# A change to a kernel

A Trainium2 kernel in Tile. Each change is traced through the code before it is run; then its result is given, and at the end why.

## The inputs

From the reference program:

~~~python
D_MODEL = 2048
BATCH = 1
SEQ = 256
DEPTH = 1
SGU_GROUPS = 8
SGU_WIDTH = 1024
SGU_GROUP_DIM = SGU_WIDTH // SGU_GROUPS
CHUNK = 128
DIFF_HEADS = 8
DIFF_HEAD_DIM = 64
DIFF_V_DIM = 2 * DIFF_HEAD_DIM
DIFF_QK_WIDTH = DIFF_HEADS * 2 * DIFF_HEAD_DIM
DIFF_WIDTH = DIFF_HEADS * DIFF_V_DIM
Q_BLOCK = 128
N_BRANCHES = 2
IN_COLS = 2 * SGU_WIDTH + 2 * DIFF_QK_WIDTH + DIFF_WIDTH + N_BRANCHES * D_MODEL
N_GROUPS = 4
EXPERTS_PER_GROUP = 4
N_EXPERTS = N_GROUPS * EXPERTS_PER_GROUP
EXPERT_FF = 512
TOP_K_IN_GROUP = 2
RMS_EPS = 1e-6
LN_EPS = 1e-5
kernel_name = "hybrid_sgu_diffattn_hmoe_encoder"
_drawn_inputs = setup_inputs
def setup_inputs(seed: int = 0) -> dict:
    key = jax.random.key(seed)
    ks = jax.random.split(key, 24)
    f32 = jnp.float32
    def nrm(k, shape, scale):
        return jax.random.normal(k, shape, f32) * scale
    L, D = DEPTH, D_MODEL
    return {
        "x": nrm(ks[0], (BATCH, SEQ, D), 1.0),
        "norm1_g": 1.0 + nrm(ks[1], (L, D), 0.02),
        "w_in": nrm(ks[2], (L, D, IN_COLS), D ** -0.5),
        "b_gate": nrm(ks[3], (L, N_BRANCHES, D), 0.02),
        "sgu_ln_g": 1.0 + nrm(ks[4], (L, SGU_WIDTH), 0.02),
        "sgu_ln_b": nrm(ks[5], (L, SGU_WIDTH), 0.02),
        "sgu_w": nrm(ks[6], (L, SGU_GROUPS, CHUNK, CHUNK), CHUNK ** -0.5),
        "sgu_b": 1.0 + nrm(ks[7], (L, SGU_GROUPS, CHUNK), 0.02),
        "lam_q1": nrm(ks[8], (L, DIFF_HEAD_DIM), 0.1),
        "lam_k1": nrm(ks[9], (L, DIFF_HEAD_DIM), 0.1),
        "lam_q2": nrm(ks[10], (L, DIFF_HEAD_DIM), 0.1),
        "lam_k2": nrm(ks[11], (L, DIFF_HEAD_DIM), 0.1),
        "diff_norm_g": 1.0 + nrm(ks[12], (L, DIFF_V_DIM), 0.02),
        "w_proj_a": nrm(ks[13], (L, SGU_WIDTH, D), SGU_WIDTH ** -0.5),
        "w_proj_b": nrm(ks[14], (L, DIFF_WIDTH, D), DIFF_WIDTH ** -0.5),
        "w_out": nrm(ks[15], (L, D, D), D ** -0.5),
        "norm2_g": 1.0 + nrm(ks[16], (L, D), 0.02),
        "router_g_w": nrm(ks[17], (L, D, N_GROUPS), D ** -0.5),
        "router_g_b": nrm(ks[18], (L, N_GROUPS), 0.01),
        "router_e_w": nrm(ks[19], (L, D, N_EXPERTS), D ** -0.5),
        "router_e_b": nrm(ks[20], (L, N_EXPERTS), 0.01),
        "w1": nrm(ks[21], (L, N_EXPERTS, D, EXPERT_FF), D ** -0.5),
        "w3": nrm(ks[22], (L, N_EXPERTS, D, EXPERT_FF), D ** -0.5),
        "w2": nrm(ks[23], (L, N_EXPERTS, EXPERT_FF, D), EXPERT_FF ** -0.5),
        "final_g": 1.0 + nrm(jax.random.fold_in(key, 99), (D,), 0.02),
    }
def setup_inputs(seed=0):
    import zlib
    import numpy as np
    out = dict(_drawn_inputs(seed))
    spreads = {}
    factors = {'b_gate': 5.726,
     'sgu_ln_g': 25.725,
     'sgu_ln_b': 25.371,
     'sgu_b': 23.414,
     'lam_k1': 12.298,
     'lam_q2': 4.567,
     'diff_norm_g': 24.237,
     'router_g_b': 23.279,
     'router_e_b': 42.534,
     'final_g': 8.104,
     'norm2_g': 8.0}
    for name, (base, spread) in spreads.items():
        noise = np.random.default_rng([zlib.crc32(name.encode()), seed]).standard_normal(out[name].shape)
        drawn = base * np.exp(spread * noise) if base else spread * noise
        out[name] = __import__('jax').numpy.asarray(drawn.astype(out[name].dtype))
    for name, factor in factors.items():
        out[name] = (out[name] * factor).astype(out[name].dtype)
    return out
~~~

## The kernel

This version passes the check below. Parts that the changes do not touch are left out, as marked.

~~~python
import math
from collections import deque
from contextlib import ExitStack
import concourse.bass as bass
import concourse.tile as tile
from concourse import mybir
from concourse._compat import with_exitstack
F32 = mybir.dt.float32
F32R = mybir.dt.float32r
BF16 = mybir.dt.bfloat16
I32 = mybir.dt.int32
AF = mybir.ActivationFunctionType
OP = mybir.AluOpType
AX = mybir.AxisListType.X
D = 2048
S = 256
NK = D // 128
HEADS = 8
NG = 4
# ... lines 20 to 28 stand in the diff
    def take(self, dtype=F32, oldest=False):
        i = self.idle.popleft() if oldest else self.idle.pop()
        self.count += 1
        t = self.pool.tile([128, 2048], dtype, name=f"slot{i}_{self.count}", tag=f"slot{i}")
        return t, i
    def give(self, *slots):
# ... lines 35 to 68 stand in the diff
    slots = Slots(slot_pool, N_SLOTS)
    def acc(name="acc"):
        return psum.tile([128, 1024], F32, name=name, tag="acc", bufs=2)
    def bank(name="bank"):
        return psum.tile([128, 512], F32, name=name, tag="bank", bufs=4)
    def wk(dtype=F32, name="wk"):
        return work.tile([128, 512], dtype, name=name, tag="wk")
    def small(shape, name, dtype=F32, bufs=2):
        return tiny.tile(shape, dtype, name=name, bufs=bufs)
    def rows(ap, n, parts=128):
# ... lines 79 to 93 stand in the diff
    for g in order:
        add(w_in[g])
    for n in range(4):
        add(pa[n])
        add(pb[n])
# ... lines 99 to 109 stand in the diff
        n = math.prod(shape)
        v = early[0][:, at[0]:at[0] + n]
        at[0] += n
        names = "abcd"[:len(shape)]
# ... lines 114 to 126 stand in the diff
    GP.memset(mhalf, -0.5)
    eps = consts.tile([128, 1], F32, name="eps")
    V.memset(eps, 1e-6)
    ones = early_tile((128,))
    V.memset(ones, 1.0)
    ident = consts.tile([128, 128], F32, name="ident")
    jp = early_tile((128,))
    GP.iota(jp, pattern=[[1, 128]], base=0, channel_multiplier=-1, allow_small_or_imprecise_dtypes=True)
    V.tensor_scalar(ident, jp, 0.0, None, op0=OP.is_equal)
    for t in range(2):
        GP.iota(dist[:, t], pattern=[[-1, S]], base=t * 128, channel_multiplier=1,
                allow_small_or_imprecise_dtypes=True)
# ... lines 139 to 176 stand in the diff
                    for j in range(4):
# ... lines 178 to 188 stand in the diff
                    for t in range(2):
                        PE.matmul(ps[:, t * 512:(t + 1) * 512], v[:, t * 128:(t + 1) * 128], w,
# ... lines 191 to 205 stand in the diff
            V.tensor_scalar(vb[:, t, i * 512:(i + 1) * 512], ps[:, t], rcol[:, t:t + 1], None, op0=OP.mult)
    bTh, bTl = None, None
    def head(h):
        p = []
        mx, z = small([128, 2, 2], "mx"), small([128, 2, 2], "z")
        for m in range(2):
            ps = bank("scores").rearrange("p (t k) -> p t k", t=2)
            r = slice(m * 64, m * 64 + 64)
            for t in range(2):
                PE.matmul(ps[:, t], qT[r, h, t * 128:(t + 1) * 128], kT[r, h], start=t == 0, stop=t == 1,
                          skip_group_check=True)
            s = wk(name=f"s{m}").rearrange("p (t k) -> p t k", t=2)
            V.scalar_tensor_tensor(s, dist, -8.0 * 2.0 ** -(h + 1), ps, op0=OP.mult, op1=OP.add)
            V.tensor_reduce(mx[:, m], s, axis=AX, op=OP.max)
            V.tensor_scalar(mx[:, m], mx[:, m], -0.125, None, op0=OP.mult)
            for t in range(2):
                SC.activation(s[:, t], s[:, t], AF.Exp, scale=0.125, bias=mx[:, m, t:t + 1],
                              accum_out=z[:, m, t:t + 1])
            p.append(s)
        V.reciprocal(z, z)
        V.tensor_scalar(z[:, 1], z[:, 1], nlam, None, op0=OP.mult)
        wT = bank("wT").rearrange("p (k q) -> p k q", k=2)
        for t in range(2):
            V.tensor_scalar(p[0][:, t], p[0][:, t], z[:, 0, t:t + 1], None, op0=OP.mult)
            V.scalar_tensor_tensor(p[0][:, t], p[1][:, t], z[:, 1, t:t + 1], p[0][:, t], op0=OP.mult, op1=OP.add)
# ... lines 231 to 238 left out
    def head_norm(h):
        o = qT[:, h:h + 2]
        sq = wk(name="osq")
        SC.activation(sq.rearrange("p (h q) -> p h q", h=2), o, AF.Square)
        ms = bank("ms")
        PE.matmul(ms, ones, sq, start=True, stop=True)
        SC.activation(sq, ms, AF.Sqrt, scale=1.0 / 128, bias=eps)
# ... lines 246 to 248 left out
    def gelu_v(i):
        ps = z_toks()
# ... lines 251 to 256 left out
    def layer_norm():
        for t in range(2):
# ... lines 259 to 264 left out
            V.tensor_tensor(vg[:, t], vg[:, t], lnp[:, 0], op=OP.mult)
            V.tensor_tensor(vg[:, t], vg[:, t], lnp[:, 1], op=OP.add)
    def spatial(g):
        ps = bank("mixed").rearrange("p (g n t) -> p g n t", g=2, n=2)
        for j in range(2):
            for n in range(2):
                PE.matmul(ps[:, j, n], vg[:, n, (g + j) * 128:(g + j + 1) * 128], sw[:, g + j],
                          start=j == 0 and n == 0, stop=j == 1 and n == 1, skip_group_check=True)
        m = wk(name="m").rearrange("p (g n t) -> p g n t", g=2, n=2)
        V.tensor_tensor(m, ps, sb[:, g:g + 2, None, :].to_broadcast([128, 2, 2, 128]), op=OP.add)
        m2 = m.rearrange("p g n t -> p g (n t)")
# ... lines 276 to 292 stand in the diff
        V.memset(earlier[:, i, :i], 1.0)
    V.scalar_tensor_tensor(dist, dist, -1.0, dist, op0=OP.mult, op1=OP.max)
    dg8 = consts.tile([128, 1], F32, name="dg8")
    V.tensor_scalar(dg8, dg, 1.0 - LAM_INIT, None, op0=OP.mult)
    lv = early_tile((4, 64))
    GP.dma_start(lv, rows(A["lam"], 256).rearrange("p (i n) -> p i n", i=4))
    nlam = consts.tile([128, 1], F32, name="nlam")
    ld = consts.tile([128, 2], F32, name="ld")
    lsc = early_tile((64,))
    for i in range(2):
        V.scalar_tensor_tensor(lsc, lv[:, 2 * i], 1.0, lv[:, 2 * i + 1], op0=OP.mult, op1=OP.mult,
                               accum_out=ld[:, i:i + 1])
    SC.activation(ld, ld, AF.Exp)
    V.tensor_scalar(nlam, ld[:, 0:1], ld[:, 1:2], LAM_INIT, op0=OP.subtract, op1=OP.add)
    V.tensor_scalar(nlam, nlam, -1.0, None, op0=OP.mult)
    evac_qk(kT, 0)
    evac_vb(0)
    bhs, bls = slots.take(F32R), slots.take(F32R)
    bh, bl = view(bhs, 8), view(bls, 8)
    vs, us = slots.take(), slots.take()
    vg, uT = view(vs, 2), view(us, 8)
    vst = early_tile((2, 2, 6))
    evac_qk(qT, 1)
    head(0)
    evac_qk(kT, 1)
    head(1)
    evac_vb(1)
    head(2)
    lns, sgs = slots.take(), slots.take()
    lnp = view(lns, 2)
    GP.dma_start(lnp[:, 0], rows(A["sgu_ln_g"], 1024))
    GP.dma_start(lnp[:, 1], rows(A["sgu_ln_b"], 1024))
    sw = sgs[0][:, :1024].rearrange("p (g t) -> p g t", g=8)
    sb = sgs[0][:, 1024:].rearrange("p (g t) -> p g t", g=8)
    GP.dma_start(sw, A["sgu_w"])
    GP.dma_start(sb, rows(A["sgu_b"], 1024).rearrange("p (g t) -> p g t", g=8))
    gelu_v(0)
    head(3)
    gelu_v(1)
    layer_norm()
    slots.give(lns)
    head(4)
    gelu_u(0)
# ... lines 336 to 339 left out
    slots.give(ks, vbs)
    ahs, als = slots.take(F32R), slots.take(F32R)
    ah, al = view(ahs, 8), view(als, 8)
    gates = [[], []]
    def gate(i, b):
        ps = z_cols()
        g = view(gates[b][i // 2], 8)[:, i % 2 * 4:i % 2 * 4 + 4]
        V.tensor_tensor(g, ps, rb4, op=OP.mult)
# ... lines 348 to 365 left out
    mhs, mls = [slots.take(F32R) for _ in range(2)], [slots.take(F32R) for _ in range(2)]
    mh, ml = [view(s, 8) for s in mhs], [view(s, 8) for s in mls]
    for n in range(4):
        ga, gb = (view(gates[b][n // 2], 8)[:, n % 2 * 4:n % 2 * 4 + 4] for b in range(2))
        pa_ps = cols_group([ah], [al], 8, 2)
        V.tensor_tensor(ga, pa_ps, ga, op=OP.mult)
        pb_ps = cols_group([bh], [bl], 8, 2)
        V.tensor_tensor(gb, pb_ps, gb, op=OP.mult)
        V.tensor_tensor(ga, ga, gb, op=OP.add)
        r = slice(n % 2 * 4, n % 2 * 4 + 4)
        split(mh[n // 2][:, r], ml[n // 2][:, r], ga)
# ... lines 377 to 408 stand in the diff
    rsqrt(r2, r2)
    late_used = [0]
    def routed(shape):
        return early_tile(shape, late_used)
    L = routed((2, NG + NE))
    for t in range(2):
        V.scalar_tensor_tensor(L[:, t], lg[:, t * 20:(t + 1) * 20], r2[:, t:t + 1], rbias, op0=OP.mult, op1=OP.add)
    NF = NG + 1
# ... lines 417 to 421 left out
    V.tensor_tensor(more, lj, li, op=OP.is_gt)
    V.tensor_tensor(same, lj, li, op=OP.is_equal)
    V.tensor_tensor(same, same, earlier[:, None, :, :].to_broadcast([128, 2 * NF, 4, 4]), op=OP.mult)
    V.tensor_tensor(more, more, same, op=OP.add)
    V.tensor_reduce(b4, more, axis=AX, op=OP.add)
    goh = routed((2, NG))
    V.tensor_scalar(goh, beat[:, :, 0], 0.0, None, op0=OP.is_equal)
    gohb = goh[:, :, :, None].to_broadcast([128, 2, NG, 4])
    sel = consts.tile([128, 2, NG, 4], BF16, name="sel")
    V.scalar_tensor_tensor(sel, beat[:, :, 1:], 1.5, gohb, op0=OP.is_lt, op1=OP.mult)
    sel = sel.rearrange("p t g e -> p t (g e)")
    rk = bank("rank")
    for i, (o, m, t) in enumerate(((0, before, 0), (16, before, 1), (16, all1, 0), (32, all1, 0), (32, all1, 1))):
# ... lines 435 to 447 stand in the diff
    V.tensor_tensor(e4, L4, mx4[:, :, None].to_broadcast([128, 2 * NF, 4]), op=OP.subtract)
    SC.activation(e4, e4, AF.Exp)
    gw = routed((2, NG))
    V.tensor_reduce(z4[:, :, 0], ex[:, :, 0], axis=AX, op=OP.add)
    V.tensor_tensor(gw, ex[:, :, 0], goh, op=OP.mult)
    V.scalar_tensor_tensor(ex[:, :, 1:], beat[:, :, 1:], 1.5, ex[:, :, 1:], op0=OP.is_lt, op1=OP.mult)
    V.tensor_reduce(z4[:, :, 1:], ex[:, :, 1:], axis=AX, op=OP.add)
# ... lines 455 to 550 stand in the diff
    rf = consts.tile([128, 2], F32, name="rf")
    def last_norm(n):
        c = slice(n * 512, (n + 1) * 512)
        for t in range(2):
            SC.activation(zf[t][:, c], xf[t][:, c], AF.Square, accum_out=sf[:, t, n:n + 1])
            V.tensor_tensor(zf[t][:, c], xf[t][:, c], gf[:, c], op=OP.mult)
    def last_scale():
        V.tensor_reduce(rf, sf, axis=AX, op=OP.add)
        V.tensor_scalar(rf, rf, 1.0 / D, 1e-6, op0=OP.mult, op1=OP.add)
# ... lines 560 to 638 stand in the diff
        rest()
        for n in range(4):
            last_norm(n)
        last_scale()
    for i in range(2):
        c = slice(i * 1024, (i + 1) * 1024)
        V.tensor_scalar(zf[0][:, c], zf[0][:, c], rf[:, 0:1], None, op0=OP.mult)
        SC.activation(zf[1][:, c], zf[1][:, c], AF.Copy, scale=rf[:, 1:2])
        for t in range(2):
            nc.sync.dma_start(out[0, t * 128:(t + 1) * 128, c], zf[t][:, c])
def layout(inputs):
    import numpy as np
    a = {k: np.asarray(v) for k, v in inputs.items()}
    c = np.ascontiguousarray
    cols = lambda w: c(w.reshape(-1, 4, 128, w.shape[1] // 512, 512).transpose(3, 0, 2, 1, 4))
    col = lambda v: c(v.reshape(-1, 128).T)
    r = np.concatenate([a["router_g_w"][0], a["router_e_w"][0]], axis=1)
# ... lines 656 to 662 stand in the diff
        "sgu_ln_b": c(a["sgu_ln_b"][0]),
        "sgu_w": c(a["sgu_w"][0].transpose(2, 0, 1)),
        "sgu_b": c(a["sgu_b"][0].reshape(-1)),
        "lam": np.concatenate([a[n][0] for n in ("lam_q1", "lam_k1", "lam_q2", "lam_k2")]),
        "w_proj_a": cols(a["w_proj_a"][0]),
        "w_proj_b": cols(a["w_proj_b"][0]),
        "w_out": cols(a["w_out"][0]),
# ... lines 670 to 678 stand in the diff
    import concourse.bacc as _bacc
    from concourse.bass_utils import run_bass_kernel_spmd as _run
    nc = _bacc.Bacc("TRN2", target_bir_lowering=False, num_devices=1)
    arrays, aps = {}, {}
    for name, a in layout(inputs).items():
        arrays[f"in_{name}_dram"] = a
        aps[name] = nc.dram_tensor(f"in_{name}_dram", a.shape, mybir.dt.from_np(a.dtype), kind="ExternalInput").ap()
    out = nc.dram_tensor("out_0_dram", (1, S, D), F32, kind="ExternalOutput").ap()
    with tile.TileContext(nc, schedule_with_timeline_sim=True) as tc:
# ... lines 688 to 690 left out
~~~

## The check

Each version is built for the chip and then run in the instruction-level simulator with its race detector on. The run must end, and the outputs must be finite and agree with the reference within bounds. A version can fail by a data race, a semaphore race, a deadlock, NaN or inf, wrong values, a read of memory that it has not written, or a refusal by the build. The simulator fills memory that was never written with NaN and refuses most reads of bytes that still belong to an earlier tile. Tile gives a tile its slot at its first write; tiles of one tag take their slots in the order in which the code first writes them, while other ready work may be reordered; a deadlock over slots is found when the kernel is built.

## Change 1, to the kernel above

~~~diff
--- before.py
+++ after.py
@@ -20,9 +20,7 @@
 NE = 16
 CAP = 64
 LAM_INIT = 0.8 - 0.6
-WHOLE_1 = (5,)
-WHOLE_2 = (5, 11)
-N_SLOTS = 20
+N_SLOTS = 26
 class Slots:
     def __init__(self, pool, n):
         self.pool, self.idle, self.count = pool, deque(range(n)), 0
@@ -35,34 +33,44 @@
         for s in slots:
             self.idle.append(s[1])
 class Stream:
-    def __init__(self, nc, slots, blocks, his, los):
-        self.nc, self.slots, self.his, self.los = nc, slots, his, los
+    def __init__(self, nc, slots, blocks):
+        self.nc, self.slots = nc, slots
         self.blocks = iter(blocks)
-    def parts(self, step=2, whole=False):
+        self.his, self.los = ([slots.take(F32R) for _ in range(2)] for _ in range(2))
+        self.turn = 0
+    def whole(self):
+        s = self.slots.take(oldest=True)
+        self.nc.sync.dma_start(s[0], next(self.blocks))
+        self.slots.give(s)
+        return s[0]
+    def parts(self, ahead=None):
         nc = self.nc
         s = self.slots.take(oldest=True)
-        nc.sync.dma_start(s[0], next(self.blocks))
-        raw = s[0].rearrange("p (k n) -> p k n", k=4)
+        block = next(self.blocks)
+        if ahead is None:
+            nc.sync.dma_start(s[0], block)
         self.slots.give(s)
-        if whole:
-            return [(k, (raw[:, k],)) for k in range(4)]
         out = []
-        for k0 in range(0, 4, step):
-            hi = self.his.tile([128, step, 512], F32R, name="hi")
-            lo = self.los.tile([128, step, 512], F32R, name="lo")
-            nc.scalar.copy(hi, raw[:, k0:k0 + step])
-            nc.vector.tensor_tensor(lo, raw[:, k0:k0 + step], hi.bitcast(F32), op=OP.subtract)
-            for k in range(step):
-                out.append((k0 + k, (hi[:, k], lo[:, k])))
+        for k in (0, 2):
+            c = slice(k * 512, k * 512 + 1024)
+            if ahead is not None:
+                ahead(k)
+                nc.sync.dma_start(s[0][:, c], block[:, c])
+            t, c2 = self.turn // 2 % 2, self.turn % 2 * 1024
+            self.turn += 1
+            hi, lo = (ring[t][0][:, c2:c2 + 1024] for ring in (self.his, self.los))
+            nc.scalar.copy(hi, s[0][:, c])
+            nc.vector.tensor_tensor(lo, s[0][:, c], hi.bitcast(F32), op=OP.subtract)
+            out += [(k + i, hi[:, i * 512:i * 512 + 512], lo[:, i * 512:i * 512 + 512]) for i in range(2)]
         return out
+    def done_with_parts(self):
+        self.slots.give(*self.his, *self.los)
 @with_exitstack
 def encoder(ctx, tc, A, out, stop=None):
     nc = tc.nc
     V, SC, PE, GP = nc.vector, nc.scalar, nc.tensor, nc.gpsimd
     consts = ctx.enter_context(tc.tile_pool(name="consts", bufs=1))
     slot_pool = ctx.enter_context(tc.tile_pool(name="slots", bufs=1))
-    his = ctx.enter_context(tc.tile_pool(name="his", bufs=4))
-    los = ctx.enter_context(tc.tile_pool(name="los", bufs=4))
     work = ctx.enter_context(tc.tile_pool(name="work", bufs=4))
     tiny = ctx.enter_context(tc.tile_pool(name="tiny", bufs=4))
     psum = ctx.enter_context(tc.tile_pool(name="psum", bufs=2, space=bass.MemoryType.PSUM))
@@ -79,15 +87,16 @@
         return bass.AP(tensor=ap.tensor, offset=ap.offset, ap=[[0, parts], [1, n]])
     def rsqrt(dst, src):
         GP.tensor_tensor(dst, src, mhalf[:, 0:1].to_broadcast(list(src.shape)), op=OP.pow)
-    def like(a, b):
-        return a if a.dtype == b.dtype else a.bitcast(b.dtype)
     def split(hi, lo, src):
         SC.copy(hi, src)
         V.tensor_tensor(lo, src, hi.bitcast(F32), op=OP.subtract)
-    w_in, pa, pb, w_out, w1, w3, w2 = (A[n] for n in ("w_in", "w_proj_a", "w_proj_b", "w_out", "w1", "w3", "w2"))
+    w_in, pa, pb, w_out, w13, w2 = (A[n] for n in ("w_in", "w_proj_a", "w_proj_b", "w_out", "w13", "w2"))
     blocks = []
+    def flat(ap):
+        names = "abcd"[:len(ap.shape) - 1]
+        return ap.rearrange(f"p {' '.join(names)} -> p ({' '.join(names)})")
     def add(ap):
-        blocks.extend(ap[i].rearrange("p k n -> p (k n)") for i in range(ap.shape[0]))
+        blocks.extend(flat(ap[i]) for i in range(ap.shape[0]))
     order = [4, 6, 8, 5, 7, 9, 2, 3, 0, 1]
     for i in range(4):
         order += [10 + i, 14 + i]
@@ -99,11 +108,11 @@
     for n in range(4):
         add(w_out[n])
     for e in range(NE):
-        for b in range(4):
-            blocks.extend(w[e, b].rearrange("p k n -> p (k n)") for w in (w1, w3))
+        add(w13[e // 2, e % 2])
     for n in range(4):
-        add(w2[n])
-    stream = Stream(nc, slots, blocks, his, los)
+        for p in range(NE // 2):
+            add(w2[n, p])
+    stream = Stream(nc, slots, blocks)
     early = slots.take()
     early_used = [0]
     def early_tile(shape, at=early_used):
@@ -114,13 +123,11 @@
         return v if len(shape) == 1 else v.rearrange(f"p ({' '.join(names)}) -> p {' '.join(names)}",
                                                      **dict(zip(names, shape)))
     dist = early_tile((2, S))
-    columns = early_tile((3 * NK + 1,))
+    columns = early_tile((4 * NK + 1,))
     nc.sync.dma_start(columns, A["columns"])
     xT = [slots.take(), slots.take()]
-    for i in range(4):
-        c = slice(i % 2 * 1024, i % 2 * 1024 + 1024)
-        nc.sync.dma_start(xT[i // 2][0][:, c], A["xT"].rearrange("p k t -> p (k t)")[:, i * 1024:(i + 1) * 1024])
-    g1, bg, dg = columns[:, :NK], columns[:, NK:3 * NK], columns[:, 3 * NK:]
+    g1, bg, dg = columns[:, :NK], columns[:, 2 * NK:4 * NK], columns[:, 4 * NK:]
+    g2 = consts.tile([128, NK], F32, name="g2")
     hTh = [slots.take(F32R), slots.take(F32R)]
     hTl = [slots.take(F32R), slots.take(F32R)]
     mhalf = consts.tile([128, 1], F32, name="mhalf")
@@ -139,38 +146,39 @@
     xv = [t[0].rearrange("p (k t) -> p k t", k=8) for t in xT]
     hh = [t[0].rearrange("p (k t) -> p k t", k=8) for t in hTh]
     hl = [t[0].rearrange("p (k t) -> p k t", k=8) for t in hTl]
-    ssq = bank("ssq")
-    for c in range(8):
-        sq = wk(name="sq")
-        xs = xv[c // 4][:, c % 4 * 2:c % 4 * 2 + 2]
-        sqv = sq.rearrange("p (k t) -> p k t", k=2)
-        if c % 2:
-            V.tensor_tensor(sqv, xs, xs, op=OP.mult)
-        else:
-            SC.activation(sqv, xs, AF.Square)
-        PE.matmul(ssq, ones, sq, start=c == 0, stop=c == 7)
-        for k in range(2):
-            i, kk = divmod(c * 2 + k, 8)
-            g = g1[:, c * 2 + k:c * 2 + k + 1]
-            SC.activation(hh[i][:, kk], xv[i][:, kk], AF.Copy, scale=g)
-            V.scalar_tensor_tensor(hl[i][:, kk], xv[i][:, kk], g, hh[i][:, kk].bitcast(F32),
-                                   op0=OP.mult, op1=OP.subtract)
-    slots.give(*xT)
     rb = early_tile((S,))
     rcol = consts.tile([128, 2], F32, name="rcol")
-    SC.copy(rb, ssq[:, :S])
-    V.tensor_tensor(rb, rb, ssq[:, S:], op=OP.add)
-    SC.activation(rb, rb, AF.Sqrt, scale=1.0 / D, bias=eps)
-    V.reciprocal(rb, rb)
-    rp = bank("rp")
-    for t in range(2):
-        PE.matmul(rp[:, t:t + 1], rb[0:1, t * 128:(t + 1) * 128], ones[0:1, 0:1], start=t == 0, stop=t == 1,
-                  skip_group_check=True)
-    V.tensor_copy(rcol, rp[:, :2])
-    def cols_group(xh, xl, nk, n_blocks):
+    def x_in(c):
+        half = xT[c // 4][0][:, c % 4 * 512:c % 4 * 512 + 512]
+        nc.sync.dma_start(half, A["xT"].rearrange("p k t -> p (k t)")[:, c * 512:(c + 1) * 512])
+        for k in range(2 * c, 2 * c + 2):
+            i, kk = divmod(k, 8)
+            SC.activation(hh[i][:, kk], xv[i][:, kk], AF.Copy, scale=g1[:, k:k + 1])
+            V.scalar_tensor_tensor(hl[i][:, kk], xv[i][:, kk], g1[:, k:k + 1], hh[i][:, kk].bitcast(F32),
+                                   op0=OP.mult, op1=OP.subtract)
+    def x_norm():
+        total = xT[0][0][:, :512]
+        for c in range(8):
+            sq = xT[c // 4][0][:, c % 4 * 512:c % 4 * 512 + 512]
+            SC.activation(sq, sq, AF.Square)
+            if c:
+                V.tensor_tensor(total, total, sq, op=OP.add)
+        ssq = bank("ssq")
+        PE.matmul(ssq, ones, total, start=True, stop=True)
+        slots.give(*xT)
+        SC.copy(rb, ssq[:, :S])
+        V.tensor_tensor(rb, rb, ssq[:, S:], op=OP.add)
+        SC.activation(rb, rb, AF.Sqrt, scale=1.0 / D, bias=eps)
+        V.reciprocal(rb, rb)
+        rp = bank("rp")
+        for t in range(2):
+            PE.matmul(rp[:, t:t + 1], rb[0:1, t * 128:(t + 1) * 128], ones[0:1, 0:1], start=t == 0, stop=t == 1,
+                      skip_group_check=True)
+        V.tensor_copy(rcol, rp[:, :2])
+    def cols_group(xh, xl, nk, n_blocks, first_of_all=False):
         ps = acc()
         for b in range(n_blocks):
-            for k, (wh, wl) in stream.parts():
+            for k, wh, wl in stream.parts(ahead=(lambda k: x_in(2 * b + k // 2)) if first_of_all else None):
                 kk = b * 4 + k
                 a, al = xh[kk // 8][:, kk % 8], xl[kk // 8][:, kk % 8]
                 for w, v, first in ((wh, a, True), (wh, al, False), (wl, a, False)):
@@ -178,11 +186,13 @@
                         PE.matmul(ps[:, j * S:(j + 1) * S], w[:, j * 128:(j + 1) * 128], v,
                                   start=kk == 0 and first and j % 2 == 0,
                                   stop=kk == nk - 1 and w is wl and j % 2 == 1, skip_group_check=True)
+        if first_of_all:
+            x_norm()
         return ps.rearrange("p (j t) -> p j t", j=4)
     def toks_group(xh, xl, nk, n_blocks):
         ps = acc()
         for b in range(n_blocks):
-            for k, (wh, wl) in stream.parts():
+            for k, wh, wl in stream.parts():
                 kk = b * 4 + k
                 a, al = xh[kk // 8][:, kk % 8], xl[kk // 8][:, kk % 8]
                 for v, w in ((a, wh), (a, wl), (al, wh)):
@@ -191,15 +201,15 @@
                                   start=kk == 0 and v is a and w is wh, stop=kk == nk - 1 and v is al)
         return ps.rearrange("p (t n) -> p t n", t=2)
     rb4 = rb[:, None, :].to_broadcast([128, 4, S])
-    def z_cols():
-        return cols_group(hh, hl, NK, 4)
+    def z_cols(first_of_all=False):
+        return cols_group(hh, hl, NK, 4, first_of_all)
     def z_toks():
         return toks_group(hh, hl, NK, 4)
     view = lambda s, k: s[0].rearrange("p (k n) -> p k n", k=k)
     qs, ks, vbs = slots.take(), slots.take(), slots.take()
     qT, kT, vb = view(qs, 8), view(ks, 8), view(vbs, 2)
     def evac_qk(dst, i):
-        V.tensor_tensor(dst[:, 4 * i:4 * i + 4], z_cols(), rb4, op=OP.mult)
+        V.tensor_tensor(dst[:, 4 * i:4 * i + 4], z_cols(dst is qT and i == 0), rb4, op=OP.mult)
     def evac_vb(i):
         ps = z_toks()
         for t in range(2):
@@ -276,17 +286,17 @@
         V.tensor_tensor(m2, m2, uT[:, g:g + 2], op=OP.mult)
         split(ah[:, g:g + 2], al[:, g:g + 2], m2)
     evac_qk(qT, 0)
+    SC.copy(g2, columns[:, NK:2 * NK])
     rw = early_tile((NK, NG + NE))
     GP.dma_start(rw, A["router_w"])
-    rbias = consts.tile([128, NG + NE], F32, name="rbias")
+    V.tensor_tensor(rw, rw, g2[:, :, None].to_broadcast([128, NK, NG + NE]), op=OP.mult)
+    rbias = early_tile((NG + NE,))
     GP.dma_start(rbias, rows(A["router_b"], NG + NE))
-    before, all1 = (consts.tile([128, 128], BF16, name=n) for n in ("before", "all1"))
+    before, all1 = (early_tile((64,)).bitcast(BF16) for _ in range(2))
     V.memset(all1, 1.0)
     V.tensor_scalar(before, jp, 0.0, None, op0=OP.is_gt)
-    iota1 = early_tile((CAP,))
+    iota1 = consts.tile([128, CAP], F32, name="iota1")
     GP.iota(iota1, pattern=[[1, CAP]], base=1, channel_multiplier=0, allow_small_or_imprecise_dtypes=True)
-    fold = consts.tile([128, CAP], F32, name="fold")
-    V.tensor_tensor(fold, ident[:, :CAP], ident[:, CAP:], op=OP.add)
     earlier = early_tile((4, 4))
     V.memset(earlier, 0.0)
     for i in range(1, 4):
@@ -377,32 +387,27 @@
         if n % 2 == 1:
             slots.give(gates[0][n // 2], gates[1][n // 2])
     slots.give(ahs, als, bhs, bls)
-    x1s = [slots.take(), slots.take()]
-    xghs, xgls = [slots.take(F32R) for _ in range(2)], [slots.take(F32R) for _ in range(2)]
-    x1, xgh, xgl = [s[0] for s in x1s], [s[0] for s in xghs], [s[0] for s in xgls]
+    x1 = [slots.take()[0] for _ in range(2)]
     for t in range(2):
         GP.dma_start(x1[t], A["x"][t])
     lg = bank("logits")
     ss = consts.tile([128, 2, 4], F32, name="ss")
     for n in range(4):
         ps = toks_group(mh, ml, NK, 4)
-        c = slice(n * 512, (n + 1) * 512)
-        g2 = wk(name="g2")
-        GP.dma_start(g2, rows(A["norm2_g"][c], 512))
-        for t in range(2):
-            V.tensor_tensor(x1[t][:, c], ps[:, t], x1[t][:, c], op=OP.add)
-            xg, xgT = wk(name="xg"), wk(name="xgT")
-            SC.activation(xgl[t][:, c], x1[t][:, c], AF.Square, accum_out=ss[:, t, n:n + 1])
-            V.tensor_tensor(xg, x1[t][:, c], g2, op=OP.mult)
+        for t in range(2):
+            x = x1[t][:, n * 512:(n + 1) * 512]
+            V.tensor_tensor(x, ps[:, t], x, op=OP.add)
             tp = bank("tp")
             for j in range(4):
-                PE.transpose(tp[:, j * 128:(j + 1) * 128], xg[:, j * 128:(j + 1) * 128], ident)
-            SC.copy(xgT, tp)
+                PE.transpose(tp[:, j * 128:(j + 1) * 128], x[:, j * 128:(j + 1) * 128], ident)
+            xT1, sq = wk(name="xT1"), wk(name="sq1")
+            SC.copy(xT1, tp)
             for j in range(4):
-                PE.matmul(lg[:, t * 20:(t + 1) * 20], xgT[:, j * 128:(j + 1) * 128], rw[:, n * 4 + j],
+                PE.matmul(lg[:, t * 20:(t + 1) * 20], xT1[:, j * 128:(j + 1) * 128], rw[:, n * 4 + j],
                           start=n == 0 and t == 0 and j == 0, stop=n == 3 and j == 3, skip_group_check=True)
-            split(xgh[t][:, c], xgl[t][:, c], xg)
+            SC.activation(sq, x, AF.Square, accum_out=ss[:, t, n:n + 1])
     slots.give(*mhs, *mls)
+    stream.done_with_parts()
     r2 = consts.tile([128, 2], F32, name="r2")
     V.tensor_reduce(r2, ss, axis=AX, op=OP.add)
     V.tensor_scalar(r2, r2, 1.0 / D, 1e-6, op0=OP.mult, op1=OP.add)
@@ -435,13 +440,15 @@
         PE.matmul(rk[:, o:o + 16], m, sel[:, t], start=i == 0, stop=i == 4, skip_group_check=True)
     place = consts.tile([128, 2, NE], F32, name="place")
     V.scalar_tensor_tensor(place, rk[:, :32].rearrange("p (t e) -> p t e", t=2), 1.0, sel, op0=OP.add, op1=OP.mult)
-    Ps = slots.take(F32R)
-    P = Ps[0].rearrange("p (t e s) -> p t e s", t=2, e=NE)
-    for e0, e1 in ((0, 2), (2, 4), (4, NE)):
-        for t in range(2):
-            shape = [128, e1 - e0, CAP]
-            V.tensor_tensor(P[:, t, e0:e1], iota1[:, None, :].to_broadcast(shape),
-                            place[:, t, e0:e1, None].to_broadcast(shape), op=OP.is_equal)
+    def one_hots(p, scaled):
+        d = consts.tile([128, 2, 2, CAP], F32, name="dup", bufs=2)
+        for t in range(2):
+            for j in range(2):
+                e = 2 * p + j
+                V.tensor_scalar(d[:, t, j], iota1, place[:, t, e:e + 1], r2[:, t:t + 1] if scaled else 1.0,
+                                op0=OP.is_equal, op1=OP.mult)
+        return d.rearrange("p t j s -> p t (j s)")
+    first = one_hots(0, scaled=True)
     ex, mx4, z4 = routed((2, NF, 4)), routed((2 * NF,)), routed((2, NF))
     e4 = ex.rearrange("p t f i -> p (t f) i")
     V.tensor_reduce(mx4, L4, axis=AX, op=OP.max)
@@ -455,96 +462,70 @@
     V.reciprocal(z4, z4)
     V.tensor_tensor(gw, gw, z4[:, :, 1:], op=OP.mult)
     V.tensor_tensor(gw, gw, z4[:, :, 0, None].to_broadcast([128, 2, NG]), op=OP.mult)
-    rc = consts.tile([128, 2, NE, 2], F32, name="rc")
-    V.tensor_tensor(rc[:, :, :, 1].rearrange("p t (g e) -> p t g e", g=NG), ex[:, :, 1:],
+    cw = consts.tile([128, 2, NE], F32, name="cw")
+    V.tensor_tensor(cw.rearrange("p t (g e) -> p t g e", g=NG), ex[:, :, 1:],
                     gw[:, :, :, None].to_broadcast([128, 2, NG, 4]), op=OP.mult)
-    V.tensor_copy(rc[:, :, :, 0], r2[:, :, None].to_broadcast([128, 2, NE]))
     over = consts.tile([128, 2, NE], F32, name="over")
-    V.scalar_tensor_tensor(over, place, CAP + 0.5, rc[:, :, :, 1], op0=OP.is_gt, op1=OP.mult)
+    V.scalar_tensor_tensor(over, place, CAP + 0.5, cw, op0=OP.is_gt, op1=OP.mult)
     most = consts.tile([128, 1], I32, name="most")
     V.tensor_reduce(most, rk[:, 32:48], axis=AX, op=OP.max)
     slots.give(early)
-    Pf = P.bitcast(F32)
-    def gather(e, into):
+    def gather(p, d):
         for c in range(4):
-            if c % 2 == 0:
-                into.append(slots.take(F32R))
-            ps = bank("gather").rearrange("p (k s) -> p k s", k=4)
+            ps = bank("gather")
             for k in range(4):
-                d = slice((c * 4 + k) * 128, (c * 4 + k + 1) * 128)
-                for i, (x, t) in enumerate(((xgh, 0), (xgh, 1), (xgl, 0), (xgl, 1))):
-                    PE.matmul(ps[:, k], x[t][:, d], P[:, t, e:e + 2], start=k == 0 and i == 0,
-                              stop=k == 3 and i == 3, skip_group_check=True)
-            v = into[c // 2][0].rearrange("p (k e s) -> p k e s", k=8, e=2)[:, c % 2 * 4:c % 2 * 4 + 4]
-            pv = ps.rearrange("p k (e s) -> p k e s", e=2)
-            split(v[:, :, :, :CAP], v[:, :, :, CAP:], pv)
+                for t in range(2):
+                    PE.matmul(ps[:, k * 128:(k + 1) * 128], x1[t][:, (c * 4 + k) * 128:(c * 4 + k + 1) * 128], d[:, t],
+                              start=k == 0 and t == 0, stop=k == 3 and t == 1, skip_group_check=True)
+            V.tensor_tensor(xg[:, c * 4:c * 4 + 4], ps.rearrange("p (k n) -> p k n", k=4),
+                            g2[:, c * 4:c * 4 + 4, None].to_broadcast([128, 4, 128]), op=OP.mult)
             yield
-        slot_scales(e)
-        yield
-    def doubled(e):
-        d = wk(name="dup").rearrange("p (t e i s) -> p t e i s", t=2, e=2, i=2)
-        for t in range(2):
-            V.tensor_copy(d[:, t], Pf[:, t, e:e + 2, None, :].to_broadcast([128, 2, 2, CAP]))
-        return d.rearrange("p t e i s -> p t e (i s)")
-    def scatters(e):
-        pt = bank("pt").rearrange("p (e t n) -> p e t n", e=2, t=2)
-        d = doubled(e)
+    slot_c = consts.tile([128, NE // 2], F32, name="slot_c")
+    def scatter(p):
+        d = one_hots(p, scaled=False)
+        pt = bank("pt")
+        for t in range(2):
+            PE.transpose(pt[:, t * 128:(t + 1) * 128], d[:, t], ident)
+            PE.matmul(pt[:, 256:258], d[:, t], cw[:, t, 2 * p:2 * p + 2], start=False, stop=True, skip_group_check=True)
+        SC.copy(PT[:, p], pt[:, :S])
         for j in range(2):
-            for t in range(2):
-                PE.transpose(pt[:, j, t], d[:, t, j], ident)
-        SC.copy(PTs[e // 8][0].rearrange("p (e t n) -> p e t n", e=8, t=2)[:, e % 8:e % 8 + 2], pt)
-    slot_rc = consts.tile([128, NE, 2], F32, name="slot_rc")
-    def slot_scales(e):
-        d = doubled(e)
-        ps = bank("slot_rc")
-        for j in range(2):
-            for t in range(2):
-                PE.matmul(ps[:, 2 * j:2 * j + 2], d[:, t, j], rc[:, t, e + j], start=j == 0 and t == 0,
-                          stop=j == 1 and t == 1, skip_group_check=True)
-        V.tensor_copy(slot_rc[:, e:e + 2], ps[:, :4].rearrange("p (e i) -> p e i", i=2))
-    gs, nxt, hids = [], [], []
-    gathering = gather(0, gs)
+            h = slice(j * 64, j * 64 + 64)
+            V.tensor_copy(slot_c[h, p:p + 1], pt[h, 256 + j:257 + j])
+    xgs, hids = slots.take(), []
+    xg = view(xgs, 16)
+    gathering = gather(0, first)
     for e in range(NE):
+        ps = bank("s13")
         if e % 2 and e + 1 < NE:
-            nxt = []
-            gathering = gather(e + 1, nxt)
-        ps = acc("s13")
-        for b in range(4):
-            next(gathering, None)
-            xgv = [g[0].rearrange("p (k e s) -> p k e s", k=8, e=2)[:, :, e % 2] for g in gs]
-            for i in range(2):
-                for k, ws in stream.parts(whole=e > 1 and 2 * b + i in WHOLE_1):
-                    kk = b * 4 + k
-                    for w in ws:
-                        PE.matmul(ps[:, i * 512:(i + 1) * 512], like(xgv[kk // 8][:, kk % 8], w), w,
-                                  start=kk == 0 and w is ws[0], stop=kk == NK - 1 and w is ws[-1])
-        for _ in gathering:
-            pass
-        f = bank("fold")
-        for i in range(2):
-            sv = wk(name="sv")
-            SC.activation(sv, ps[:, i * 512:(i + 1) * 512], AF.Copy, scale=slot_rc[:, e, 0:1])
-            for j in range(4):
-                PE.matmul(f[:, i * 256 + j * CAP:i * 256 + (j + 1) * CAP], sv[:, j * 128:(j + 1) * 128], fold,
-                          start=i == 0 and j == 0, stop=i == 1 and j == 3, skip_group_check=True)
-        if e % 4 == 0:
-            hids.append(slots.take(F32R))
-        hid = view(hids[-1], 4)[:, e % 4].rearrange("p (k s) -> p k s", k=4)
-        hw = wk(name="hw")
-        SC.activation(hw[:, :256], f[:, :256], AF.Silu)
-        V.tensor_tensor(hw[:, :256], hw[:, :256], f[:, 256:], op=OP.mult)
-        split(hid[:, :, :CAP], hid[:, :, CAP:], hw[:, :256].rearrange("p (k s) -> p k s", k=4))
-        if e % 2:
-            slots.give(*gs)
-            gs = nxt
-        if e == NE - 3:
-            slots.give(*xghs, *xgls)
-            PTs = [slots.take(F32R), slots.take(F32R)]
-        if e >= NE - 3:
-            for j in ((0, 2, 4), (6, 8, 10), (12, 14))[e - NE + 3]:
-                scatters(j)
-    slots.give(Ps)
-    PT = [s[0].rearrange("p (e n) -> p e n", e=8) for s in PTs]
+            gathering = gather(e // 2 + 1, one_hots(e // 2 + 1, scaled=True))
+        for b in range(8):
+            if e == 0 and b % 2 == 0:
+                next(gathering, None)
+            w = stream.whole().rearrange("p (i k n) -> p i k n", i=2, k=2)
+            for k in range(2):
+                kk = b * 2 + k
+                for i in range(2):
+                    PE.matmul(ps[i * CAP:(i + 1) * CAP], xg[:, kk, e % 2 * CAP:e % 2 * CAP + CAP], w[:, i, k],
+                              start=kk == 0, stop=kk == NK - 1)
+            if e % 2 and b % 2:
+                next(gathering, None)
+        sv = wk(name="sv")
+        SC.copy(sv, ps)
+        f = bank("f").rearrange("p (j i s) -> p j i s", j=4, i=2)
+        for j in range(4):
+            PE.transpose(f[:, j], sv[:, j * 128:(j + 1) * 128], ident)
+        if e % 8 == 0:
+            hids.append(slots.take())
+        hid = view(hids[-1], 8)[:, e % 8].rearrange("p (k s) -> p k s", k=4)
+        SC.activation(hid, f[:, :, 0], AF.Silu)
+        V.tensor_tensor(hid, hid, f[:, :, 1], op=OP.mult)
+        if e == NE - 4:
+            PTs = slots.take(F32R)
+            PT = view(PTs, 8)
+        if e >= NE - 4:
+            for j in range(2):
+                scatter((e - NE + 4) * 2 + j)
+    slots.give(xgs)
     xf, zf, gf = [slots.take()[0] for _ in range(2)], [slots.take()[0] for _ in range(2)], slots.take()[0]
     GP.dma_start(gf, rows(A["final_g"], D))
     sf = consts.tile([128, 2, 4], F32, name="sf")
@@ -560,79 +541,85 @@
         rsqrt(rf, rf)
     for n in range(4):
         ya = acc("y").rearrange("p (t n) -> p t n", t=2)
-        for e in range(NE):
-            hid = view(hids[e // 4], 4)[:, e % 4].rearrange("p (k s) -> p k s", k=4)
+        for p in range(NE // 2):
             ps = bank("ye")
-            for k, ws in stream.parts(whole=e in WHOLE_2):
-                for w in ws:
-                    PE.matmul(ps, like(hid[:, k], w), w, start=k == 0 and w is ws[0], stop=k == 3 and w is ws[-1])
+            for b in range(2):
+                w = stream.whole().rearrange("p (j k n) -> p j k n", j=2, k=2)
+                for k in range(2):
+                    for j in range(2):
+                        hid = view(hids[p // 4], 8)[:, (2 * p + j) % 8].rearrange("p (k s) -> p k s", k=4)
+                        PE.matmul(ps[j * CAP:(j + 1) * CAP], hid[:, b * 2 + k], w[:, j, k],
+                                  start=b == 0 and k == 0, stop=b == 1 and k == 1)
             yh, yl = wk(F32R, name="yh"), wk(F32R, name="yl")
-            sc = slot_rc[:, e, 1:2]
+            sc = slot_c[:, p:p + 1]
             SC.activation(yh, ps, AF.Copy, scale=sc)
             V.scalar_tensor_tensor(yl, ps, sc, yh.bitcast(F32), op0=OP.mult, op1=OP.subtract)
             for y in (yh, yl):
                 for t in range(2):
-                    PE.matmul(ya[:, t], PT[e // 8][:, e % 8, t * 128:(t + 1) * 128], y,
-                              start=e == 0 and y is yh, stop=e == NE - 1 and y is yl)
+                    PE.matmul(ya[:, t], PT[:, p, t * 128:(t + 1) * 128], y,
+                              start=p == 0 and y is yh, stop=p == NE // 2 - 1 and y is yl)
         c = slice(n * 512, (n + 1) * 512)
         for t in range(2):
             V.tensor_tensor(xf[t][:, c], ya[:, t], x1[t][:, c], op=OP.add)
         last_norm(n)
     def rest():
         idle = [s[0] for s in (slots.take() for _ in range(len(slots.idle)))]
-        h2, g2, hidT, raws = idle[:2], idle[2], idle[3], idle[4:8]
-        nc.sync.dma_start(g2, rows(A["norm2_g"], D))
+        h2, g2r, hidT, raws = idle[:2], idle[2], idle[3], idle[4:8]
+        nc.sync.dma_start(g2r, rows(A["norm2_g"], D))
         h2v = [h.rearrange("p (k t) -> p k t", k=8) for h in h2]
         for t in range(2):
             for n in range(4):
                 c = slice(n * 512, (n + 1) * 512)
                 xg = wk(name="xg")
-                V.scalar_tensor_tensor(xg, x1[t][:, c], r2[:, t:t + 1], g2[:, c], op0=OP.mult, op1=OP.mult)
+                V.scalar_tensor_tensor(xg, x1[t][:, c], r2[:, t:t + 1], g2r[:, c], op0=OP.mult, op1=OP.mult)
                 tp = bank("tp").rearrange("p (k t) -> p k t", k=4)
                 for j in range(4):
                     PE.transpose(tp[:, j], xg[:, j * 128:(j + 1) * 128], ident)
                 V.tensor_copy(h2v[n // 2][:, n % 2 * 4:n % 2 * 4 + 4, t * 128:(t + 1) * 128], tp)
-        turn, eid = consts.tile([128, 1], F32, name="turn"), consts.tile([128, NE], F32, name="eid")
+        turn, eid, mask, ce = (hidT[:, 1536 + 32 * i:1536 + 32 * i + n] for i, n in enumerate((1, NE, NE, 2)))
         V.memset(turn, 0.0)
         GP.iota(eid, pattern=[[1, NE]], base=0, channel_multiplier=0, allow_small_or_imprecise_dtypes=True)
-        ce, mask = consts.tile([128, 2], F32, name="ce"), consts.tile([128, NE], F32, name="mask")
         hv = hidT[:, :1024].rearrange("p (k t) -> p k t", k=4)
-        with tc.For_i(0, NE, 1) as e:
-            V.tensor_scalar(mask, eid, turn, None, op0=OP.is_equal)
-            V.tensor_scalar(turn, turn, 1.0, None, op0=OP.add)
-            for t in range(2):
-                V.scalar_tensor_tensor(hidT[:, 1024:1024 + NE], over[:, t], 1.0, mask, op0=OP.mult, op1=OP.mult,
-                                       accum_out=ce[:, t:t + 1])
-            s1, s3 = acc("o1"), acc("o3")
-            for w, ps in ((w1, s1), (w3, s3)):
-                for b in range(4):
-                    raw = raws[b]
-                    nc.sync.dma_start(raw, w[bass.ds(e, 1), b].rearrange("o p k n -> p (o k n)"))
-                    for k in range(4):
-                        kk = b * 4 + k
-                        for t in range(2):
-                            PE.matmul(ps[:, t * 512:(t + 1) * 512], h2v[kk // 8][:, kk % 8, t * 128:(t + 1) * 128],
-                                      raw[:, k * 512:(k + 1) * 512], start=kk == 0, stop=kk == NK - 1)
-            for t in range(2):
-                c = slice(t * 512, (t + 1) * 512)
-                h = wk(name="h")
-                SC.activation(h, s1[:, c], AF.Silu)
-                V.scalar_tensor_tensor(h, h, ce[:, t:t + 1], s3[:, c], op0=OP.mult, op1=OP.mult)
-                tp = bank("tp").rearrange("p (k t) -> p k t", k=4)
-                for j in range(4):
-                    PE.transpose(tp[:, j], h[:, j * 128:(j + 1) * 128], ident)
-                V.tensor_copy(hv[:, :, t * 128:(t + 1) * 128], tp)
-            for n in range(4):
-                raw = raws[n]
-                nc.sync.dma_start(raw, w2[n, bass.ds(e, 1)].rearrange("o p k n -> p (o k n)"))
-                ps = acc("o2")
+        with tc.For_i(0, NE // 2, 1) as p:
+            for i in range(2):
+                V.tensor_scalar(mask, eid, turn, None, op0=OP.is_equal)
+                V.tensor_scalar(turn, turn, 1.0, None, op0=OP.add)
                 for t in range(2):
-                    for k in range(4):
-                        PE.matmul(ps[:, t * 512:(t + 1) * 512], hv[:, k, t * 128:(t + 1) * 128],
-                                  raw[:, k * 512:(k + 1) * 512], start=k == 0, stop=k == 3)
-                    c = slice(n * 512, (n + 1) * 512)
-                    V.tensor_tensor(xf[t][:, c], ps[:, t * 512:(t + 1) * 512], xf[t][:, c], op=OP.add)
-    slots.give(*hids, *PTs)
+                    V.scalar_tensor_tensor(hidT[:, 1024:1024 + NE], over[:, t], 1.0, mask, op0=OP.mult, op1=OP.mult,
+                                           accum_out=ce[:, t:t + 1])
+                s13 = acc("o1"), acc("o3")
+                for b in range(8):
+                    raw = raws[b % 4]
+                    nc.sync.dma_start(raw, w13[bass.ds(p, 1), i, b].rearrange("o p i k n -> p (o i k n)"))
+                    for k in range(2):
+                        kk = b * 2 + k
+                        for w in range(2):
+                            for t in range(2):
+                                PE.matmul(s13[w][:, t * 512:(t + 1) * 512],
+                                          h2v[kk // 8][:, kk % 8, t * 128:(t + 1) * 128],
+                                          raw[:, (w * 2 + k) * 512:(w * 2 + k + 1) * 512],
+                                          start=kk == 0, stop=kk == NK - 1)
+                for t in range(2):
+                    c = slice(t * 512, (t + 1) * 512)
+                    h = wk(name="h")
+                    SC.activation(h, s13[0][:, c], AF.Silu)
+                    V.scalar_tensor_tensor(h, h, ce[:, t:t + 1], s13[1][:, c], op0=OP.mult, op1=OP.mult)
+                    tp = bank("tp").rearrange("p (k t) -> p k t", k=4)
+                    for j in range(4):
+                        PE.transpose(tp[:, j], h[:, j * 128:(j + 1) * 128], ident)
+                    V.tensor_copy(hv[:, :, t * 128:(t + 1) * 128], tp)
+                for n in range(4):
+                    raw = raws[n]
+                    nc.sync.dma_start(raw.rearrange("p (b k n) -> p b k n", b=2, k=2),
+                                      w2[n, bass.ds(p, 1), :, :, i].rearrange("o b p k n -> p (o b) k n"))
+                    ps = acc("o2")
+                    for t in range(2):
+                        for k in range(4):
+                            PE.matmul(ps[:, t * 512:(t + 1) * 512], hv[:, k, t * 128:(t + 1) * 128],
+                                      raw[:, k * 512:(k + 1) * 512], start=k == 0, stop=k == 3)
+                        c = slice(n * 512, (n + 1) * 512)
+                        V.tensor_tensor(xf[t][:, c], ps[:, t * 512:(t + 1) * 512], xf[t][:, c], op=OP.add)
+    slots.give(*hids, PTs)
     most_v = nc.values_load(most[0:1, 0:1], min_val=0, max_val=S)
     last_scale()
     with tc.If(most_v > CAP):
@@ -656,7 +643,7 @@
     return {
         "x": c(a["x"][0].reshape(2, 128, D)),
         "xT": c(a["x"][0].T.reshape(NK, 128, S).transpose(1, 0, 2)),
-        "columns": c(np.concatenate([col(a["norm1_g"][0]), col(a["b_gate"][0].reshape(-1)),
+        "columns": c(np.concatenate([col(a["norm1_g"][0]), col(a["norm2_g"][0]), col(a["b_gate"][0].reshape(-1)),
                                      col(a["diff_norm_g"][0])], axis=1)),
         "w_in": cols(a["w_in"][0]),
         "sgu_ln_g": c(a["sgu_ln_g"][0]),
@@ -670,9 +657,8 @@
         "norm2_g": c(a["norm2_g"][0]),
         "router_w": c(r.reshape(NK, 128, NG + NE).transpose(1, 0, 2)),
         "router_b": c(np.concatenate([a["router_g_b"][0], a["router_e_b"][0]])),
-        "w1": c(a["w1"][0].reshape(NE, 4, 4, 128, 512).transpose(0, 1, 3, 2, 4)),
-        "w3": c(a["w3"][0].reshape(NE, 4, 4, 128, 512).transpose(0, 1, 3, 2, 4)),
-        "w2": c(a["w2"][0].reshape(NE, 4, 128, 4, 512).transpose(3, 0, 2, 1, 4)),
+        "w13": c(np.stack([a["w1"][0], a["w3"][0]], 1).reshape(NE // 2, 2, 2, 8, 2, 128, 512).transpose(0, 1, 3, 5, 2, 4, 6)),
+        "w2": c(a["w2"][0].reshape(NE // 2, 2, 2, 2, 128, 4, 512).transpose(5, 0, 2, 4, 1, 3, 6)),
         "final_g": c(a["final_g"]),
     }
 def kernel(**inputs):
~~~

### Trace

1. The diff, in order.
 - `N_SLOTS` goes from 20 to 26; tags `slot0` to `slot25`.
 - `Stream` takes four ring slots and splits into views of them; pools `his` and `los` go.
 - `w13`/`w2` layouts and `flat` change, and `columns` grows to 65.
 - `xT` arrives inside the first group (`x_in`), and the norm runs after it (`x_norm`, banks `ssq`, `rp`).
 - `g2` is folded into `rw`; `rbias`, `before` and `all1` move to `early`; `iota1` moves to `consts`; `fold` goes.
 - The `w_out` loop transposes `x` directly.
 - `one_hots` (tag `dup`, 2 bufs), `gather`, `scatter` (bank `pt`), `slot_c` and the column-packed `s13` and `ye` banks are new.
 - `rest` loops over pairs, with its scratch in `hidT`.

2. Expert weight layout. w1/w3 stacked give [16, 2, 2048, 512], reshaped to (pair, i, w, b, k, 128, 512). The transpose (0,1,3,5,2,4,6) gives (pair, i, b, p, w, k, n). `w13[e // 2, e % 2]` yields 8 blocks [128, 2, 2, 512] of 2048 floats, and `whole()` is viewed as `i=2, k=2`, matching. For `w2`, (pair, j, b, k, p, n4, n) becomes (n4, pair, b, p, j, k, n). That matches `j=2, k=2` too.

3. First group. `ahead(k)` gives c = 2b + k//2: b=0 gives 0 and 1, b=3 gives 6 and 7. So `hh` chunks 4b to 4b+3 are written before the matmuls of block b. The lambda is called inside the same trip, so b is not stale. In `x_norm`, c=0 squares `total` in place, and c=1..7 square and add. `rb` is written before the first evacuation multiplies by it. This order holds.

4. Ring. `turn` 0,1,2,3 yields (slot 0, half 0), (0, half 1), (1, half 0), (1, half 1), then wraps. The overwritten views are of live tiles, so Tile orders the rewrite after the matmul reads. Ring tiles are returned only after the `w_out` loop, where `parts` is last used.

5. Early tile. Printed allocations are dist 512, columns 65, ones 128, jp 128, rb 256, rw 320, rbias 20, before 64, all1 64, earlier 16, lv 256, lsc 64, vst 24: 1917 floats, under 2048. The routed tiles restart at 0. L takes 40, the comparisons about 320, and the rest about 120, which stays in `dist` and does not reach `before` or `earlier`. No live operand is hit by the printed shapes.

6. Gather into `xg` while it is read. For odd e, `next(gathering)` runs after b = 1, 3, 5, 7. After b=1 the readers have used kk 0..3, and the generator writes chunks 0..3. After b=7 it writes 12..15. For e=0 the steps precede b = 0, 2, 4, 6, writing 0..3 before kk 0. No chunk is lost.

7. Packed outputs. `ps[i * CAP:(i + 1) * CAP]` starts at partition 0 or 64. Could the `start` for i=1 clear i=0? The Trainium skill's PSUM page makes the zero region the bank times the quadrants written. Quadrants 0-1 and 2-3 are disjoint, so both sums survive.

8. `scatter(p)`, bank `pt`. Trip t=0: `PE.transpose(pt[:, 0:128], ...)`, then the matmul into columns 256:258 with `start=False`. Trip t=1: a transpose into 128:256, then the matmul again with `start=False`. Does the t=0 product survive? No `start` is passed to the transpose. If it starts its own group, it clears the bits of the whole bank over all four quadrants. The t=0 matmul then overwrites, which is fine. The t=1 transpose clears 256:258 as well, so the t=1 matmul overwrites the t=0 product. Slots holding tokens 0..127 would then get weight 0 in `slot_c`, and the routed output of the first half of the tokens vanishes. If instead the transpose clears nothing, the t=0 matmul adds onto whatever bits the former user of the bank left. Neither reading gives the right sum in this order. This is a value fault, visible only if the kernel builds.

9. Space. Each slot is [128, 2048] at 4 bytes, 8192 bytes per partition, and each has its own tag in a `bufs=1` pool. Are all 26 used? `take(oldest=True)` does `popleft` and `give` appends, so the streaming of 32 projection and 128 expert blocks cycles through every idle index. `rest` also takes every idle slot. So 26 tags exist: 26 × 8192 = 212992 bytes, which is exactly 208 KiB.

10. The rest of SBUF. `work`: tag `wk`, [128, 512] F32, 4 bufs, 8192 bytes. `consts`: ident 512, dup 2 × 1024, iota1 256, place, cw and over 128 each, g2 and sel 64 each, and about twelve small ones padded to 32 bytes: roughly 3.6 KB. `tiny` adds at least 128 bytes. The total is about 225000 bytes, near 220 KiB.

11. The old version for comparison: 20 × 8192 = 163840, plus `his` and `los` at 4 × 4096 each = 32768, plus `work` 8192, makes 204800 bytes (200 KiB), and a few KiB of constants. That lies under 208 KiB. The change frees 32 KiB of rings but adds 48 KiB of slots, a net growth of 16 KiB.

12. The limit. The Trainium skill's SBUF page gives 224 KiB active per partition on trn2, less 16 KiB for the DMA-descriptor scratch: about 208 KiB usable. The `Bacc` construction is unchanged and `GP.dma_start` is still used, so nothing printed gives the scratch back. The slots alone fill 208 KiB, and `work` and `consts` bring the sum some 12 KiB past it. Moving `rbias`, `before`, `all1` and the scratch of `rest` out of `consts` saves under 1 KiB. Only an allocator that ignored the carveout would admit this total, since 220 is below 224.

13. `rest`. The `turn`, `eid`, `mask` and `ce` views sit at 1536, 1568, 1600 and 1632 in `hidT`, clear of `hv` (0..1023) and of the product at 1024. `w13` with a dynamic pair and static i, b gives 2048 floats, and `w2[n, p, :, :, i]` gives 4 × 512 in (b, k) order, so k indexes hid chunk b*2+k. These shapes agree.

14. Weighing. Two faults stand: the space total, which would be met when pools are placed during the build, and the lost half of `slot_c`, which would show only in the outputs. The first comes earlier, and it rests on the 208 KiB figure. The forecast is a refusal for lack of SBUF, with wrong values as the runner-up should the allocator offer the full 224 KiB.

Verdict before the run: the build refuses it (chance of passing: 12 in 100).

### Result

The version was refused by the build.

~~~text
ValueError: Not enough space for pool "slots" with 208 kb per partition, max_allocated=0 in MemoryType.SB. There was 204.21875 kb per partition left
  Pool allocated at kernel.py:73
  line 674, in kernel: encoder(tc, aps, out)
~~~

## Trying a fix

Steps 9 to 12 found this: pool `slots` asks 26 × 8 = 208 kb, while 204.21875 kb are left and `work` needs 8. `N_SLOTS` sets it; four ring slots on the old 20 make 24. Step 8 found the `pt` fault, mended by transposing before the products.

~~~diff
--- before.py
+++ after.py
@@ -21,5 +21,5 @@
 CAP = 64
 LAM_INIT = 0.8 - 0.6
-N_SLOTS = 26
+N_SLOTS = 24
 class Slots:
     def __init__(self, pool, n):
@@ -487,5 +487,7 @@
         for t in range(2):
             PE.transpose(pt[:, t * 128:(t + 1) * 128], d[:, t], ident)
-            PE.matmul(pt[:, 256:258], d[:, t], cw[:, t, 2 * p:2 * p + 2], start=False, stop=True, skip_group_check=True)
+        for t in range(2):
+            PE.matmul(pt[:, 256:258], d[:, t], cw[:, t, 2 * p:2 * p + 2], start=t == 0, stop=t == 1,
+                      skip_group_check=True)
         SC.copy(PT[:, p], pt[:, :S])
         for j in range(2):
~~~

24 slots take 192 kb; with `work` at 8, about 4.2 kb remain for `tiny`, whose left-out tiles are likely small. The unchanged phases fitted 20 slots, so with the four ring slots they fit 24. In `pt` the t=0 product clears bits only, and t=1 adds to it. The risks are the left-out slot holders, a deadlock over slots, and a value fault that the refusal hid. A pass is more likely than not. Chance of passing: 75 in 100.

The patched version passed the check.

The run confirms that 24 slots, `work`, `consts` and `tiny` fit, and that no slot deadlock follows; it was not run on a chip. The forecast's small `tiny` and the slot holders were guesses at left-out lines, borne out by the pass. The patch cures the shortage and keeps the rings as slots, but gives up two slots, and with them some room for early loads. The `pt` hunk was not tested alone, so its need is not proven.

## Why change 1 failed

All SBUF pools open together share one budget per partition, and a `bufs=1` pool whose tiles are placed without `offset=` pays for every tag in full. The Trainium skill's SBUF page gives the budget: 224 KiB less 16 for the DMA-descriptor scratch. Before the change, 160 KiB of slots, 32 KiB of rings and 8 KiB of `work` left 8 KiB for the small pools.

The rule for `pt`, from the skill's PSUM page, is that a `start` clears the written-bits of the whole bank on its quadrants, so no other `start` on that bank and those quadrants may come between two products that accumulate there.

On a chip. The build refuses this version, so no program exists and nothing reaches a chip.

The trace in hindsight. The forecast was right, for the right cause; steps 9 to 12 decided it. Step 9 is false in "32 projection and 128 expert blocks": `w_in` adds 18 × 4 = 72, `w_proj_a`, `w_proj_b` and `w_out` add 32, `w13` adds 128 and `w2` adds 4 × 8 × 2 = 64, so 104 and 192. All 26 tags are still used. The refusal agrees with step 12: the scratch was not given back. Step 5 leaned partly on left-out routed tiles. Step 8's second fault was never run by itself: the build refused the version that had it, and the patched version has both transposes before the products.

To carry over. When a change trades small pools for more full-size slots, total every pool in bytes per partition against 224 KiB less the DMA scratch that the kernel's constructor call leaves in place.
